# A change to a kernel

A Trainium2 kernel in Tile for eight cores. Each change is traced through the code before it is run; then its result is given, and at the end why.

## The inputs

From the reference program:

~~~python
D_MODEL = 1024
BATCH = 1
SEQ = 2048
DEPTH = 1
D_MIX = D_MODEL
N_GROUPS = 4
GROUP = D_MIX // N_GROUPS
HEAD_DIM = 64
LRU_BLOCKS = GROUP // HEAD_DIM
LRU_BLOCK_DIM = GROUP // LRU_BLOCKS
LRU_CONV = 4
LRU_C = 8.0
SC_CONV = 3
FOX_HEADS = GROUP // HEAD_DIM
NSA_HEADS = GROUP // HEAD_DIM
CMP_LEN = 32
CMP_STRIDE = 16
CMP_HIDDEN = 128
SLC_BLOCK = 64
SLC_TOPK = 16
WINDOW = 512
Q_BLOCK = 128
REL_BUCKETS = 32
REL_MAX_DIST = 128
D_FF = ((8 * D_MODEL // 3 + 255) // 256) * 256
NEG_INF = -1e30
BIG = 1e30
RMS_EPS = 1e-6
C_LRU_X = 0
C_LRU_G = C_LRU_X + GROUP
C_SC_B = C_LRU_G + GROUP
C_SC_C = C_SC_B + GROUP
C_SC_X = C_SC_C + GROUP
C_FOX_Q = C_SC_X + GROUP
C_FOX_K = C_FOX_Q + GROUP
C_FOX_V = C_FOX_K + GROUP
C_FOX_F = C_FOX_V + GROUP
C_NSA_Q = C_FOX_F + FOX_HEADS
C_NSA_KV = C_NSA_Q + GROUP
C_NSA_G = C_NSA_KV + 6 * HEAD_DIM
N_IN = C_NSA_G + 3 * NSA_HEADS
kernel_name = "hymba_style_hybrid_lru_conv_fox_nsa"
~~~

The reference program's inputs, by name, type and shape, before any split over the cores:

~~~text
x: bfloat16 [1, 2048, 1024]
norm_mix: bfloat16 [1, 1024]
w_in: bfloat16 [1, 1024, 2704]
lru_conv_w: bfloat16 [1, 4, 256]
lru_conv_b: bfloat16 [1, 256]
lru_w_gates: bfloat16 [1, 2, 4, 64, 64]
lru_b_gates: bfloat16 [1, 2, 256]
lru_lambda: bfloat16 [1, 256]
sc_conv_w: bfloat16 [1, 3, 256]
fox_f_bias: bfloat16 [1, 4]
fox_qk_norm: bfloat16 [1, 2, 64]
nsa_qk_norm: bfloat16 [1, 4, 64]
nsa_cmp_pos: bfloat16 [1, 2, 32, 64]
nsa_cmp_w1: bfloat16 [1, 2, 32, 64, 128]
nsa_cmp_w2: bfloat16 [1, 2, 128, 64]
nsa_gate_bias: bfloat16 [1, 12]
rel_bias: bfloat16 [32, 4]
out_norm: bfloat16 [1, 4, 256]
w_out: bfloat16 [1, 1024, 1024]
norm_ffn: bfloat16 [1, 1024]
w_gate_up: bfloat16 [1, 1024, 5632]
w_down: bfloat16 [1, 2816, 1024]
~~~

## The kernel

This version passes the check below. Parts that the changes do not touch are left out, as marked.

~~~python
import math
import numpy as np
import ml_dtypes
import concourse.bass as bass
from concourse import mybir
F32 = mybir.dt.float32
F16 = mybir.dt.float16
BF16 = mybir.dt.bfloat16
AF = mybir.ActivationFunctionType
OP = mybir.AluOpType
AX = mybir.AxisListType
DBG = None
SEQ, DM, NIN, DFF = 2048, 1024, 2704, 2816
EPS = 1e-6
MASK = -30000.0
NEG = -1e30
T_COMP, T_CMP, T_LRU, T_SC = 10, 15, 5, 20
ONE2 = float(np.array([0x3C003C00], np.uint32).view(np.float32)[0])
def input_shard_spec():
    return {}
def _bucket(d):
    d = np.maximum(d, 0)
    f = (np.log(np.maximum(d, 1).astype(np.float32) / np.float32(16)) / np.float32(math.log(8.0))
         * np.float32(16)).astype(np.int32)
    return np.where(d < 16, d, np.minimum(16 + f, 31))
def _consts():
    i16 = np.arange(16)
    c32 = np.zeros((8, 128, 144), np.float32)
    cm16 = np.full((8, 128, 80), MASK, np.float16)
    near = np.zeros((8, 33, 32, 128), np.float32)
    k = np.arange(128)
    for c in range(8):
        hm = np.ones(48, np.float32)
        if c == 0:
            hm[0:3] = 0
        c32[c, :48, 0] = hm
        c32[c, :, 1 + c] = 1.0
        for m in range(2):
            p = np.arange(128)
# ... lines 40 to 48 left out
        for jq in range(2):
            for i in range(16):
# ... lines 51 to 54 left out
                for kk in range(128):
                    if ok[kk]:
                        near[c, bk[kk], q, kk] += 1
                        near[c, 31, q, kk] -= 1
                    else:
                        near[c, 32, q, kk] = 1
    oh2 = np.zeros((33, 16, 9), np.float32)
    sh = np.zeros((8, 9, 16, 128), np.float16)
    for u in range(9):
        for i in range(16):
            d = 16 * (u - 1) + i + 1
            if u < 8 and d >= 0:
                oh2[int(_bucket(np.array([d]))[0]), i, u] += 1
                oh2[31, i, u] -= 1
            else:
                oh2[32, i, u] = 1
    for c in range(8):
# ... lines 72 to 76 left out
    E = np.zeros((32, 8, 16, 16), np.float16)
# ... lines 78 to 81 left out
    s = np.arange(32)
    ov = np.zeros((128, 32), np.float32)
    ov[:127] = np.clip(np.minimum(n[:, None] * 16 + 32, s[None] * 64 + 64)
                       - np.maximum(n[:, None] * 16, s[None] * 64), 0, 32)
    tri = (k[:, None] <= k[None, :]).astype(np.float32)
# ... lines 87 to 93 left out
    f32s = np.concatenate([tri, np.ones((128, 128))], 1).astype(np.float32)
    bfs = np.concatenate([bones, np.ones((128, 128)), ov, np.eye(128)], 1).astype(bf)
    qc = np.zeros((4, 1024), np.float16)
    qc[1:4] = -64.0
    one = np.ones((1, 8192), np.float16)
    return dict(qc=qc, one=one, c32=c32, cm16=cm16, near=near.astype(bf), oh2=oh2.reshape(33, 144).astype(bf), sh=sh,
                E=E.reshape(32, 2048), f32s=f32s, bfs=bfs, id16=np.eye(128, dtype=np.float16),
                gsel=gsel.reshape(12, 768).astype(np.float16))
def kernel(tc, ins, outs):
    nc = tc.nc
    V, S, G, T, Y = nc.vector, nc.scalar, nc.gpsimd, nc.tensor, nc.sync
    C = _consts()
    H = {}
    for kname, arr in C.items():
        h = nc.inline_tensor(np.ascontiguousarray(arr), name="hk_" + kname)
        H[kname] = h.ap() if hasattr(h, "ap") and callable(h.ap) else h
    pid = Y.partition_id()
    x = ins["x"]
    out = outs[0]
    GRP = [list(range(8))]
    def dump(name, ap, shape=None, dt=None):
        if DBG is None:
            return
        d = nc.dram_tensor("dbg_" + name, list(ap.shape), ap.dtype)
        DBG[name] = "dbg_" + name
        Y.dma_start(out=d[:], in_=ap)
    def ins_of(r):
        return getattr(r, "ins", None) or getattr(r, "instruction", None) or r
    def act(o, i, f, **kw):
        return S.activation(o, i, f, **kw)
    with tc.sbuf_pool(name="pp", bufs=1) as P, tc.sbuf_pool(name="wr", bufs=5) as W8, \
            tc.sbuf_pool(name="wk", bufs=2) as K, tc.sbuf_pool(name="ov", bufs=1) as OV, \
            tc.psum_pool(name="ps", bufs=1) as PS:
        def ov(off, shape, dt, name):
            return OV.tile(shape, dt, name=name, offset=off)
        def k1(shape, dt=F32, name="w1k"):
            return K.tile(shape, dt, name=name, tag="w1k", bufs=5)
        def sc(dt=F32, n=512):
            return PS.tile([128, n], dt, name="sc", tag="sc", bufs=5)
        def zt(dt=F32, n=512):
            return PS.tile([128, n], dt, name="po", tag="po", bufs=2)
        def mt(dt=F32, n=512):
            return PS.tile([128, n], dt, name="mt", tag="mt", bufs=1)
        S.preload_act_table_set("natural_log_exp_and_others")
        xt = P.tile([128, 2, 1024], BF16, name="xt")
        xh = P.tile([48, 1024], BF16, name="xh", tag="xhp")
# ... lines 140 to 145 left out
        c32 = P.tile([128, 144], F32, name="c32")
        Y.dma_start(out=c32[:], in_=H["c32"][bass.ds(pid, 1), :, :].rearrange("o p f -> (o p) f"))
        prow = P.tile([8, 128], BF16, name="prow")
        S.dma_start(out=prow[0:8, :], in_=ins["norm_mix"][0].rearrange("(k p) -> k p", p=128))
        id16 = P.tile([128, 128], F16, name="id16")
        S.dma_start(out=id16[:], in_=H["id16"])
        bfs = P.tile([128, 416], BF16, name="bfs")
        S.dma_start(out=bfs[:], in_=H["bfs"])
        bones, onesb, ovl, idb = bfs[:, 0:128], bfs[:, 128:256], bfs[:, 256:288], bfs[:, 288:416]
        prw2 = P.tile([6, 128], BF16, name="prw2")
        for hh in range(2):
            cs_ = slice(64 * hh, 64 * hh + 64)
            G.dma_start(out=prw2[0:2, cs_], in_=ins["fox_qk_norm"][0])
            G.dma_start(out=prw2[2:6, cs_], in_=ins["nsa_qk_norm"][0])
        win = ins["w_in"][0].rearrange("(k p) n -> p k n", p=128)
        def w8(eng, loads, shape):
            t = W8.tile([128, 4096], BF16, name="w8")
            n = int(np.prod(shape))
            v = t[:, :n].rearrange("p (a b) -> p a b", a=shape[0])
            for dst, src in loads(v):
                eng.dma_start(out=dst, in_=src)
            return v
        def halves(v, lst, nh=2):
            r = []
            for (a, b, src) in lst:
                kk = src.shape[1]
                for hh in range(nh):
                    sl = slice(hh * kk // nh, (hh + 1) * kk // nh)
                    r.append((v[:, sl, a:b], src[:, sl, :]))
            return r
        wA = w8(Y, lambda v: halves(v, [(256, 512, win[:, :, 1792:2048])], 1), (8, 512))
        wB = w8(Y, lambda v: halves(v, [(4, 400, win[:, :, 2308:2704])], 2), (8, 400))
        Y.dma_start(out=wB[:, :, 0:4], in_=win[:, :, 2048:2052])
        Y.dma_start(out=wA[:, :, 0:256], in_=win[:, :, 1536:1792])
        sh = ov(37632, [9, 16, 128], F16, "sh")
        Y.dma_start(out=sh[:], in_=H["sh"][bass.ds(pid, 1), :, :, :].rearrange("o p a b -> (o p) a b"))
        nearoh = ov(8192, [33, 32, 128], BF16, "nearoh")
        Y.dma_start(out=nearoh[:], in_=H["near"][bass.ds(pid, 1), :, :, :].rearrange("o p a b -> (o p) a b"))
        cm16 = P.tile([128, 80], F16, name="cm16")
        Y.dma_start(out=cm16[:], in_=H["cm16"][bass.ds(pid, 1), :, :].rearrange("o p f -> (o p) f"))
        wC = w8(Y, lambda v: halves(v, [(256, 512, win[:, :, 2052:2308])], 1), (8, 512))
        Y.dma_start(out=wC[:, :, 0:256], in_=win[:, :, 1280:1536])
        posr = P.tile([32, 2, 64], BF16, name="posr")
        G.dma_start(out=posr[:], in_=ins["nsa_cmp_pos"][0].rearrange("s l d -> l s d"))
        fb = P.tile([1, 4], BF16, name="fb")
        G.dma_start(out=fb[:], in_=ins["fox_f_bias"][0:1, :])
        prw3 = P.tile([38, 128], BF16, name="prw3")
        def rows(r0, n, src):
            G.dma_start(out=prw3[r0:r0 + n, :], in_=src)
        rows(16, 2, ins["lru_conv_b"][0].rearrange("(t p) -> t p", p=128))
        rows(18, 4, ins["lru_b_gates"][0].rearrange("g (t p) -> (g t) p", p=128))
        rows(22, 2, ins["lru_lambda"][0].rearrange("(t p) -> t p", p=128))
        rows(24, 8, ins["lru_conv_w"][0].rearrange("k (t p) -> (k t) p", p=128))
        rows(32, 6, ins["sc_conv_w"][0].rearrange("k (t p) -> (k t) p", p=128))
        rows(0, 8, ins["norm_ffn"][0].rearrange("(k p) -> k p", p=128))
        rows(8, 8, ins["out_norm"][0].rearrange("g (t p) -> (g t) p", p=128))
        rel2 = P.tile([33, 4], BF16, name="rel2")
        V.memset(rel2[32:33, :], MASK)
        G.dma_start(out=rel2[0:32, :], in_=ins["rel_bias"][:, :])
        oh2 = P.tile([33, 16, 9], BF16, name="oh2")
        G.dma_start(out=oh2[:].rearrange("p a b -> p (a b)"), in_=H["oh2"])
        w2t = P.tile([128, 2, 64], BF16, name="w2t")
        G.dma_start(out=w2t[:], in_=ins["nsa_cmp_w2"][0].rearrange("s m d -> m s d"))
        gb = P.tile([1, 12], BF16, name="gb")
        G.dma_start(out=gb[:], in_=ins["nsa_gate_bias"][0:1, :])
        lwg = P.tile([128, 2, 2, 128], BF16, name="lwg")
        V.memset(lwg[:], 0.0)
        lws = ins["lru_w_gates"][0].rearrange("g (t b) i j -> b i g t j", b=2)
        for b in range(2):
            for g in range(2):
                G.dma_start(out=lwg[64 * b:64 * b + 64, g, :, 64 * b:64 * b + 64], in_=lws[b, :, g])
        gsel = P.tile([12, 768], F16, name="gsel")
        Y.dma_start(out=gsel[:], in_=H["gsel"])
        f32s = P.tile([128, 256], F32, name="f32s")
        Y.dma_start(out=f32s[:], in_=H["f32s"])
        tri, onesf = f32s[:, 0:128], f32s[:, 128:256]
        Kf = P.tile([128, 4, 8, 256], F16, name="Kf", tag="kf")
        Ks = P.tile([128, 8, 256], F16, name="Ks", tag="ks")
        Kw = P.tile([128, 8, 256], F16, name="Kw", tag="kw")
        Qf = P.tile([128, 4, 256], F16, name="Qf")
        Qs = P.tile([128, 4, 256], F16, name="Qs")
        Qw = P.tile([128, 4, 256], F16, name="Qw")
        UL = P.tile([128, 8, 64], F32, name="UL")
        CL = P.tile([128, 8, 64], F32, name="CL")
        LO = 29440
        epsc = P.tile([128, 1], F32, name="epsc")
        V.memset(epsc[:], EPS)
        for hh in range(2):
            V.memset(Kf[64:128, 2 * hh:2 * hh + 2].rearrange("p a b c -> p (a b c)").bitcast(F32), 0.0)
        onec = P.tile([128, 1], F32, name="onec")
        V.memset(onec[:], 1.0)
        xnT = ov(24576, [128, 8, 304], F16, "xnT")
        rr = P.tile([128, 4], F32, name="rr")
        junk = K.tile([128, 1024], BF16, name="junk", tag="ptw", bufs=2)
        ss = P.tile([128, 4], F32, name="ss")
        xs = ov(29440, [128, 3, 1024], F16, "xs")
        jv = K.tile([128, 1024], BF16, name="junkv", tag="ptw", bufs=2)
        V.scalar_tensor_tensor(jv[:], xt[:, 0, :], 1.0, xt[:, 0, :], OP.mult, OP.mult, accum_out=ss[:, 0:1])
        act(junk[:], xt[:, 1, :], AF.Square, accum_out=ss[:, 1:2])
        for m in range(2):
            act(rr[:, m:m + 1], ss[:, m:m + 1], AF.Ln, scale=1.0 / DM, bias=epsc[:])
            act(rr[:, m:m + 1], rr[:, m:m + 1], AF.Exp, scale=-0.5)
            V.tensor_scalar(xs[:, m, :], xt[:, m, :], rr[:, m:m + 1], None, OP.mult)
        pp_ = mt(BF16, 1024)
        T.transpose(pp_[:, 0:8], prow[0:8, :], idb[:8, :8])
        g1 = P.tile([128, 8], F32, name="g1")
        V.tensor_copy(g1[:], pp_[:, 0:8])
        for kp in range(4):
            pt = sc(F16, 1024)
# ... lines 255 to 270 left out
        def zmm(ps, wv, c0, n=256, cw=128):
            for k in range(8):
                mm = T.matmul(ps, lhsT=wv[:, k, c0:c0 + cw], rhs=xnT[:, k, 0:n], start=(k == 0), stop=(k == 7))
            return mm
        lo, hi = slice(0, 64), slice(64, 128)
        def qknorm(ps, nt, gain, outs_, perm=False):
            pv = ps[:].rearrange("p (t x) -> p t x", t=2)[:, 0:nt, :]
            sq = K.tile([128, 2, 256], BF16, name="sq")
            act(sq[:, 0:nt, :], pv, AF.Square)
            st = zt()
            T.matmul(st[:, 0:256 * nt], lhsT=bones, rhs=sq[:, 0:nt, :], start=True, stop=True)
            ri = K.tile([128, 2, 256], F32, name="ri")
            rf = ri[:, 0:nt, :].rearrange("p a b -> p (a b)")
            act(rf, st[:, 0:256 * nt], AF.Ln, scale=1.0 / 64, bias=epsc[:])
            act(rf, rf, AF.Exp, scale=-0.5)
            for (dst, t, r) in outs_:
                if perm:
                    V.scalar_tensor_tensor(dst.rearrange("p (i j) -> p j i", j=16),
                                           pv[r, t].rearrange("p (j i) -> p j i", i=16), gain[r],
                                           ri[r, t].rearrange("p (j i) -> p j i", i=16), OP.mult, OP.mult)
                else:
                    V.scalar_tensor_tensor(dst, pv[r, t], gain[r], ri[r, t], OP.mult, OP.mult)
        pp_ = mt(BF16, 1024)
        T.transpose(pp_[:, 0:6], prw2[:], idb[:6, :6])
        gq = P.tile([128, 4], F32, name="gq")
        V.tensor_scalar(gq[:, 0:1], pp_[:, 0:1], 0.125, None, OP.mult)
        V.tensor_copy(gq[:, 1:2], pp_[:, 1:2])
        V.tensor_scalar(gq[:, 2:3], pp_[:, 2:3], 0.125, None, OP.mult)
        V.tensor_copy(gq[0:64, 3:4], pp_[0:64, 4:5])
        V.tensor_copy(gq[64:128, 3:4], pp_[64:128, 5:6])
        kcn = P.tile([64, 1], F32, name="kcn")
        V.tensor_copy(kcn[:], pp_[0:64, 3:4])
        kfs = ov(LO + 6144, [64, 4, 256], F16, "kfs")
        ksw = P.tile([64, 2, 256], F16, name="ksw")
        vtk = P.tile([128, 2, 392], F16, name="vtk")
        kvx = P.tile([128, 16, 18], F16, name="kvx")
        for m in range(2):
            ps = sc()
            ts = slice(128 * m, 128 * m + 128)
            for k in range(8):
                T.matmul(ps[:, 0:256], lhsT=xnT[:, k, ts], rhs=wA[:, k, 256:512], start=(k == 0), stop=(k == 7))
# ... lines 312 to 321 left out
            fl = K.tile([128, 2, 4], F32, name="fl")
# ... lines 323 to 327 left out
        ps = sc()
# ... lines 329 to 333 left out
        ps = sc()
# ... lines 335 to 338 left out
        ps = sc()
        for t in range(2):
            mm_nq = zmm(ps[:, 256 * t:256 * t + 256], wC, 256 + 128 * t)
        qknorm(ps, 2, gq[:, 2:3], [(Qs[0:64, 2 * t + r, :], t, (lo, hi)[r]) for t in range(2) for r in range(2)])
        VLs = [ov(50176 + 6272 * m, [128, 8, 392], F16, "VL%d" % m) for m in range(2)]
        with tc.collective(replica_groups=GRP, shared_outs=[VLs[0][:], VLs[1][:], Kf[0:64], Kw[0:64]], sems=3) as cc:
            s1, s2, s3 = cc.sems
# ... lines 346 to 355 left out
        ET = mybir.EngineType
        man = tc.manual_schedule(engines={ET.PE, ET.Activation, ET.DVE, ET.SP})
        man.__enter__()
        NBW = P.tile([128, 4, 80], F16, name="NBW")
        V.memset(NBW[:, :, 32:64], 0.0)
        pn = sc()
        for q in range(32):
            T.matmul(pn[:, 4 * q:4 * q + 4], lhsT=nearoh[:, q, :], rhs=rel2[:], start=True, stop=True)
        V.tensor_copy(NBW[:, :, 0:32], pn[:, 0:128].rearrange("p (q h) -> p h q", h=4))
        V.tensor_copy(NBW[:, :, 64:80], cm16[:, 64:80].unsqueeze(1).to_broadcast([128, 4, 16]))
        for (t_, r0) in ((Qw, 64), (Kw, 64), (Qf, 64), (Qs, 96), (Ks, 96)):
            v_ = t_[r0:128]
            v_ = v_.rearrange("p a b c -> p (a b c)") if len(v_.shape) == 4 else v_.rearrange("p a b -> p (a b)")
            G.memset(v_.bitcast(F32), 0.0)
        Y.dma_start(out=Ks[64:96].rearrange("p a b -> p (a b)"), in_=H["E"])
# ... lines 371 to 377 left out
        with tc.issue_after(trig):
            wD = w8(G, lambda v: halves(v, [(0, 512, win[:, :, 0:512])]), (8, 512))
            w1t = W8.tile([128, 4096], BF16, name="w8")[:].rearrange("p (l m) -> p l m", m=128)
            w1s = ins["nsa_cmp_w1"][0].rearrange("s l d m -> s d l m")
            for s in range(2):
                G.dma_start(out=w1t[64 * s:64 * s + 64], in_=w1s[s])
        mark = {}
        clock = [0]
        def flat(t):
            return t.rearrange("p a b -> p (a b)")
        def ready(name, lag=1):
            return name in mark and clock[0] >= mark[name] + lag
        def until(name, lag=1):
            while not ready(name, lag):
                yield
        def at(t_):
            while clock[0] < t_:
                yield
        def setm(name):
            mark[name] = clock[0]
        def sig_steps(v):
            V.tensor_scalar(v, v, 1e30, 1.0, OP.min, OP.add)
            yield
            act(v, v, AF.Ln)
            act(v, v, AF.Exp, scale=-1.0)
            yield
        def gelu_steps(dst, xv_, n, off):
            w = ov(off, [128, n], F32, "ge%d" % off)
            act(w[:], xv_, AF.Square)
            yield
            V.scalar_tensor_tensor(w[:], w[:], 1.0 / 0.044715, xv_, OP.add, OP.mult)
            yield
            act(w[:], w[:], AF.Exp, scale=-2.0 * math.sqrt(2.0 / math.pi) * 0.044715)
            yield
            yield from sig_steps(w[:])
            V.tensor_mul(dst, xv_, w[:])
        mixed = P.tile([128, 8, 256], F16, name="mixed")
        def group_norm(g, y):
            sq = k1([128, 2, 256], BF16)
            act(flat(sq[:]), flat(y), AF.Square)
            yield
            st = sc()
            for t in range(2):
                T.matmul(st[:, 0:256], lhsT=onesb, rhs=sq[:, t, :], start=(t == 0), stop=(t == 1))
            yield
            ri = k1([128, 256])
            act(ri[:], st[:, 0:256], AF.Ln, scale=1.0 / 256, bias=epsc[:])
            act(ri[:], ri[:], AF.Exp, scale=-0.5)
            yield
            for t in range(2):
                V.scalar_tensor_tensor(mixed[:, 2 * g + t, :], y[:, t, :], og[:, 2 * g + t:2 * g + t + 1], ri[:],
                                       OP.mult, OP.mult)
        pf = P.tile([128, 40], F32, name="pf")
        g2, og, lcb = pf[:, 0:8], pf[:, 8:16], pf[:, 16:18]
        lcw, scw = pf[:, 24:32], pf[:, 32:38]
        nbg = P.tile([128, 4], F32, name="nbg")
        kap = P.tile([128, 4, 2], F32, name="kap")
        lam = pf[:, 22:24]
        dcv = ov(LO + 16384, [128, 2, 4, 128], BF16, "dcv")
        dsc = ov(LO + 18432, [128, 2, 3, 128], BF16, "dsc")
        def params():
            pp_ = mt(BF16, 1024)
            T.transpose(pp_[:, 0:38], prw3[:], idb[:38, :38])
            pq_ = sc(BF16, 1024)
            T.transpose(pq_[:, 0:32], posr[:].rearrange("p a b -> p (a b)"), idb[:32, :32])
            V.tensor_copy(pf[:, 0:38], pp_[:, 0:38])
            V.tensor_scalar(nbg[:], pf[:, 18:22], -1.0, None, OP.mult)
            V.tensor_copy(kvx[:, :, 16:18].rearrange("p l a -> p a l"), pq_[:, 0:32].rearrange("p (a l) -> p a l", a=2))
            for t in range(2):
                for k in range(4):
                    G.tensor_scalar(dcv[:, t, k, :], idb, lcw[:, 2 * k + t:2 * k + t + 1], None, OP.mult)
            for t in range(2):
                for k in range(3):
                    G.tensor_scalar(dsc[:, t, k, :], idb, scw[:, 2 * k + t:2 * k + t + 1], None, OP.mult)
            yield
            act(kap[:, 0, :], lam, AF.Abs)
            act(kap[:, 0, :], kap[:, 0, :], AF.Exp, scale=-1.0)
            act(kap[:, 0, :], kap[:, 0, :], AF.Ln, bias=onec[:])
            yield
            V.tensor_scalar(kap[:, 1, :], lam, -1.0, 0.0, OP.mult, OP.max)
            V.tensor_add(kap[:, 0, :], kap[:, 0, :], kap[:, 1, :])
            V.tensor_scalar(kap[:, 1, :], kap[:, 0, :], -8.0, None, OP.mult)
            setm("pf")
            yield
        def fox_q():
            ps = sc()
            zmm(ps[:, 0:256], wC, 0)
            yield
            zmm(ps[:, 256:512], wC, 128)
            pv = ps[:].rearrange("p (t x) -> p t x", t=2)
            yield
            sq = K.tile([128, 2, 256], BF16, name="sq")
            act(sq[:], pv, AF.Square)
            st = mt()
            T.matmul(st[:], lhsT=bones, rhs=sq[:], start=True, stop=True)
            yield
            ri = K.tile([128, 2, 256], F32, name="ri")
            act(flat(ri[:]), st[:], AF.Ln, scale=1.0 / 64, bias=epsc[:])
            act(flat(ri[:]), flat(ri[:]), AF.Exp, scale=-0.5)
            yield
            for t in range(2):
                for r, r_ in enumerate((lo, hi)):
                    V.scalar_tensor_tensor(Qf[0:64, 2 * t + r, :], pv[r_, t], gq[r_, 0:1], ri[r_, t], OP.mult, OP.mult)
                yield
            setm("Qf")
        fac = [P.tile([128, 2, 256], F16, name="gf%d" % b) for b in range(3)]
        def gates():
            gts = P.tile([12, 256], F16, name="gts")
            gtf = P.tile([12, 256], F32, name="gtf")
            ps = sc()
            for hh in range(2):
                T.matmul(ps[0:12, 128 * hh:128 * hh + 128], lhsT=gb[:], rhs=onesb[0:1, :], start=(hh == 0), stop=False)
            for k in range(8):
                T.matmul(ps[0:12, 0:256], lhsT=wB[:, k, 388:400], rhs=xnT[:, k, 0:256], start=False, stop=(k == 7))
            yield
            act(gtf[:], ps[0:12, 0:256], AF.Exp, scale=-1.0)
            yield
            V.tensor_scalar(gtf[:], gtf[:], 1e30, 1.0, OP.min, OP.add)
            yield
            act(gtf[:], gtf[:], AF.Ln)
            act(gts[:], gtf[:], AF.Exp, scale=-1.0)
            yield
            for b in (2, 0, 1):
                pg = sc()
                for hp_ in range(2):
                    T.matmul(pg[:, 256 * hp_:256 * hp_ + 256], lhsT=gsel[:, 256 * b + 128 * hp_:256 * b + 128 * hp_ + 128],
                             rhs=gts[:], start=(hp_ == 0), stop=(hp_ == 1))
                yield
                V.tensor_copy(flat(fac[b][:]), pg[:])
            setm("gates")
            yield
        Va = ov(0, [128, 16, 6, 128], F16, "Va")
        G.memset(Va[:, :, :, 64:128].bitcast(F32).rearrange("p a b c -> p (a b) c"), ONE2)
        zer = P.tile([128, 128], F16, name="zer")
        V.memset(zer[:], 0.0)
        def values():
            lg = P.tile([128, 16, 4], F32, name="lg")
            for v0, v1 in ((4, 6), (0, 4)):
                for m in range(2):
                    if v0 == 0:
                        V.tensor_copy(lg[:, 8 * m:8 * m + 8, :], VLs[m][:, :, 384:392].bitcast(F32))
                    V.tensor_copy(Va[:, 8 * m:8 * m + 8, v0:v1, 0:64],
                                  VLs[m][:, :, 64 * v0:64 * v1].rearrange("p j (v d) -> p j v d", d=64))
                    if v0 == 0:
                        yield
                if v0:
                    setm("Va")
                    yield
            pl = mt()
            T.matmul(pl[:, 0:64], lhsT=tri, rhs=lg[:].rearrange("p j h -> p (j h)"), start=True, stop=True)
            T.matmul(pl[:, 64:128], lhsT=onesf, rhs=lg[:].rearrange("p j h -> p (j h)"), start=True, stop=True)
            cs3 = P.tile([128, 4, 64], F32, name="cs3")
            zz, tot, inc, cw = cs3[:, 0, :], cs3[:, 1, :], cs3[:, 2, :], cs3[:, 3, :]
            V.memset(zz, 1.0)
            V.memset(zz.rearrange("p (h j) -> p h j", j=16)[:, :, 0:1], 0.0)
            yield
            V.tensor_copy(tot.rearrange("p (h j) -> p j h", j=16), pl[:, 64:128].rearrange("p (j h) -> p j h", h=4))
            V.tensor_tensor_scan(inc, zz, tot, 0.0, OP.mult, OP.add)
            V.tensor_sub(inc, inc, tot)
            V.tensor_tensor(cw.rearrange("p (j h) -> p j h", h=4), pl[:, 0:64].rearrange("p (j h) -> p j h", h=4),
                            inc.rearrange("p (h j) -> p j h", j=16), OP.add)
            V.tensor_scalar(cw, cw, 1.0 / 64, None, OP.mult)
            yield
            c3 = P.tile([128, 16, 4, 3], F16, name="c3")
            cwv = cw.rearrange("p (j h) -> p j h", h=4)
            V.tensor_copy(c3[:, :, :, 0], cwv)
            V.tensor_tensor(cwv, cwv, c3[:, :, :, 0], OP.subtract)
            V.tensor_copy(c3[:, :, :, 1], cwv)
            V.tensor_tensor(cwv, cwv, c3[:, :, :, 1], OP.subtract)
            V.tensor_copy(c3[:, :, :, 2], cwv)
            yield
            cT = ov(50176, [12, 8, 16, 16], F16, "cT")
            for jh in range(2):
                pcc = sc(F16, 1024)
                for j in range(8):
                    T.transpose(pcc[0:12, 128 * j:128 * j + 128], c3[:, 8 * jh + j].rearrange("p h t -> p (h t)"), id16[:])
                (V.tensor_copy if jh == 0 else S.copy)(
                    cT[:, :, :, 8 * jh:8 * jh + 8].rearrange("p r i j -> p j r i"),
                    pcc[0:12, :].rearrange("p (j r i) -> p j r i", r=8, i=16))
                yield
            for h in range(4):
                Y.dma_start(out=Kf[65:68, h, :, :], in_=cT[3 * h:3 * h + 3].rearrange("p r i j -> p r (i j)"))
            setm("crow")
        ULs = P.tile([128, 64], F32, name="ULs")
        hb = P.tile([128, 2], F32, name="hb")
        BT = P.tile([128, 4, 16, 16], F16, name="BT")
        late = {}
        yb = ov(LO + 8192, [128, 2, 256], F32, "yb")
        def kv_in():
            ps = sc()
            zmm(ps[:, 0:256], wB, 4)
            yield
            V.tensor_copy(kvx[:, :, 0:16].rearrange("p l j -> p j l"), ps[:, 0:256].rearrange("p (j l) -> p j l", l=16))
            setm("kvx")
            yield
        def comp():
            pus = [mt(), sc()]
            for hf in range(2):
                for l in range(16):
                    for s in range(2):
                        r = slice(64 * s, 64 * s + 64)
                        T.matmul(pus[s][:, 18 * hf:18 * hf + 18], lhsT=w1t[r, 16 * hf + l, :],
                                 rhs=kvx[r, l, :], start=(l == 0), stop=(l == 15))
                if hf == 0:
                    yield
            for s in range(2):
                pu = pus[s]
                V.tensor_copy(ULs[:, 32 * s:32 * s + 32].rearrange("p (a j) -> p a j", a=2),
                              pu[:, 0:36].rearrange("p (a j) -> p a j", a=2)[:, :, 0:16])
                V.tensor_copy(hb[:, s:s + 1], pu[:, 16:17])
                V.tensor_tensor(hb[:, s:s + 1], hb[:, s:s + 1], pu[:, 35:36], OP.add)
            with tc.collective(replica_groups=GRP, shared_outs=[UL[:], Ks[0:64]], sems=2) as cc:
                s0, s4 = cc.sems
                n0 = cc.remote_dma_broadcast_einops(UL[:], ULs[:], remote_sem=s0, repeat="R p f -> S p R f")
                n4 = cc.remote_dma_broadcast_einops(Ks[0:64], ksw[:, 0, :], remote_sem=s4, repeat="R p f -> S p R f")
                trig2 = cc.last_trigger.ins
                cc.wait_inc(s0, n0, acquire=[UL[:]])
                cc.wait_inc(s4, n4, acquire=[Ks[0:64]])
            with tc.issue_after(trig2):
                late["wE"] = w8(G, lambda v: halves(v, [(0, 512, win[:, :, 512:1024])]), (8, 512))
                late["wF"] = w8(G, lambda v: halves(v, [(0, 256, win[:, :, 1024:1280])], 1), (8, 256))
            hold = P.tile([1, 8], F32, name="hold")
            Y.dma_start(out=hold[:], in_=UL[0:1, 0, 0:8])
            wos = ins["w_out"][0].rearrange("(k p) n -> p k n", p=128)
            late["wo"] = [w8(Y, lambda v, i=i: halves(v, [(0, 512, wos[:, :, 512 * i:512 * i + 512])]), (8, 512))
                          for i in range(2)]
            yield
        def bias_cmp():
            pn = sc()
# ... lines 607 to 609 left out
            tsb = P.tile([9, 4, 16], F16, name="tsb")
            V.tensor_copy(tsb[:].rearrange("p h i -> p i h"), pn[0:9, 0:64].rearrange("p (i h) -> p i h", h=4))
            yield
            for jh in range(2):
# ... lines 614 to 617 left out
                yield
                (V.tensor_copy if jh == 0 else S.copy)(
                    BT[:, :, 8 * jh:8 * jh + 8, :].rearrange("p h j i -> p j h i"),
                    pb[:].rearrange("p (j h i) -> p j h i", h=4, i=16))
            setm("BT")
            yield
        yd = P.tile([128, 2, 256], F32, name="yd")
        yc = P.tile([128, 2, 256], F32, name="yc")
        def fin_act(po, clamp=False):
            rs = K.tile([64, 512], F32, name="rs", bufs=2)
            if clamp:
                V.tensor_scalar(rs[:], po[64:128, :], 1e-30, None, OP.max)
                act(rs[:], rs[:], AF.Ln)
            else:
                act(rs[:], po[64:128, :], AF.Ln)
            act(rs[:], rs[:], AF.Exp, scale=-1.0)
            return rs
        def fin_dve(po, rs, kind, hp):
# ... lines 636 to 645 left out
            if kind == "w":
                G.tensor_tensor(yd[:, hp, :], tmp[:], f_[:, hp, :], OP.mult)
            else:
                tm2 = k1([128, 256])
                G.tensor_tensor(tm2[:], tmp[:], f_[:, hp, :], OP.mult)
                G.tensor_tensor(yd[:, hp, :], yd[:, hp, :], tm2[:], OP.add)
        def cmp_steps():
            kcT = P.tile([64, 128], F16, name="kcT")
            vca = P.tile([128, 128], BF16, name="vca")
            V.memset(vca[:, 64:128], 1.0)
            hd = K.tile([128, 2, 16, 8], F32, name="hd", bufs=1)
# ... lines 657 to 663 left out
            hg = K.tile([128, 256], F16, name="hg", bufs=1)
# ... lines 665 to 670 left out
            sq = K.tile([64, 128], BF16, name="sqc", bufs=1)
            act(sq[:], pk[0:64, 0:128], AF.Square)
            kct = K.tile([64, 128], F32, name="kct", bufs=1)
# ... lines 674 to 679 left out
            ric = K.tile([64, 128], F32, name="ric", bufs=1)
# ... lines 681 to 687 left out
            pcT = P.tile([128, 4, 256], BF16, name="pcT", tag="xhp")
            pc = ov(54272, [128, 8, 128], BF16, "pc")
            nm = K.tile([128, 8], F32, name="nm", bufs=1)
            sm = K.tile([128, 8], F32, name="sm", bufs=1)
            for m in range(2):
                ts = slice(128 * m, 128 * m + 128)
                ps = sc()
                for h in range(4):
# ... lines 696 to 722 left out
            im = K.tile([128, 3, 64], F32, name="im", bufs=1)
            im8 = K.tile([128, 8, 32], F32, name="im8", bufs=1)
# ... lines 725 to 731 left out
            m8 = K.tile([128, 2, 2, 8], F32, name="m8", bufs=1)
# ... lines 733 to 737 left out
            sn = K.tile([128, 64], F16, name="sn", bufs=1)
# ... lines 739 to 758 left out
        xr = P.tile([128, 2, 16, 19], F16, name="xr")
        ga = ov(LO, [128, 2, 256], F32, "ga")
        ya = ov(LO + 2048, [128, 2, 256], F32, "ya")
        hl = ov(LO + 4096, [128, 2, 256], F32, "hl")
        Ac = ov(LO + 6144, [128, 2, 256], F32, "Ac")
        th = ov(LO + 8192, [128, 2, 2, 256], F32, "th")
        aa = ov(LO + 12288, [128, 2, 2, 256], F32, "aa")
        xc = P.tile([128, 2, 256], F16, name="xc")
        def lru1():
# ... lines 768 to 814 left out
            CLs = P.tile([128, 64], F32, name="CLs")
# ... lines 816 to 821 left out
        def carry():
            yield from until("comp", 0)
            with tc.collective(replica_groups=GRP, shared_outs=[CL[:]], sems=1) as cc:
                (s0,) = cc.sems
                n0 = cc.remote_dma_broadcast_einops(CL[:], late["CLs"][:], remote_sem=s0, repeat="R p f -> S p R f")
                cc.wait_inc(s0, n0, acquire=[CL[:]])
            setm("CL")
        def lru_gate():
            ps = sc()
            zmm(ps[:, 0:256], wD, 256)
            yield
            zmm(ps[:, 256:512], wD, 384)
            yield
            act(flat(ga[:]), ps[:], AF.Copy)
            yield
            yield from gelu_steps(flat(ga[:]), flat(ga[:]), 512, 57472)
            yield
        def short_conv():
            wE, wF = late["wE"], late["wF"]
            for t in range(2):
# ... lines 842 to 844 left out
                cs = K.tile([128, 304], F32, name="cs", bufs=1)
# ... lines 846 to 849 left out
                u = K.tile([128, 16, 19], F16, name="u", bufs=1)
# ... lines 851 to 869 left out
        def lru_finish():
            yield from until("CL", 3)
            for t in range(2):
                ah = K.tile([128, 2, 129], F32, name="ah", bufs=1)
# ... lines 874 to 876 left out
                hp = K.tile([128, 136], F32, name="hp", bufs=1)
# ... lines 878 to 880 left out
                hs = K.tile([128, 16, 8], F32, name="hs", bufs=1)
                V.tensor_tensor(hs[:], hp[:, 0:128].rearrange("p (j r) -> p j r", r=8),
                                c32[:, 1:9].unsqueeze(1).to_broadcast([128, 16, 8]), OP.mult)
                hin = K.tile([128, 16], F32, name="hin", bufs=1)
# ... lines 885 to 899 left out
        TILES = dict(w=((0, 1, 2), (3, 4, 5), (6, 7, 8), (9, 10, 11), (12, 13, 14, 15)),
                     f=((0,), (1,), (2,), (3,), (4,), (5,), (6,), (7, 13, 14, 15), (8, 9), (10, 11, 12)))
        TILES["s"] = TILES["f"]
        MR = dict(f=64, s=96, w=64)
        units = [(kd, hp) for kd in ("w", "f", "s") for hp in range(2)]
        def layout(kind, blocks):
            o, r = 0, []
            for j in blocks:
                W = min(80, 256 - 16 * j) if kind == "w" else 256 - 16 * j
                r.append((j, o, W))
                o += 2 * W
            return r, o
        def scores(kind, hp, blocks, ps):
            lay, tot = layout(kind, blocks)
            hs = slice(2 * hp, 2 * hp + 2)
            mm = []
            if kind == "w" and blocks[0] < 12:
                mm.append((ps[:, 0:480].rearrange("p (b x) -> p b x", b=3), id16[:],
                           NBW[:, hs, :].rearrange("p h x -> p (h x)").unsqueeze(1).to_broadcast([128, 3, 160])))
            for (j, o, W) in lay:
                v = ps[:, o:o + 2 * W].rearrange("p (h x) -> p h x", h=2)
                if kind == "f":
                    for hh in range(2):
                        mm.append((v[:, hh, :], Kf4[:, 2 * hp + hh, j, :], Qf[:, 2 * hp + hh, 16 * j:256]))
                else:
                    mm.append((v, (Ks4 if kind == "s" else Kw4)[:, j, :], Qk[kind][:, hs, 16 * j:16 * j + W]))
            for (j, o, W) in lay:
                v = ps[:, o:o + 2 * W].rearrange("p (h x) -> p h x", h=2)
# ... lines 928 to 937 left out
        def defer(d, fn):
            later.append((clock[0] + d, fn))
        def p1_stream():
            for ui, (kind, hp) in enumerate(units):
                need = dict(w=[], f=["Qf", "crow"], s=["sel"])[kind]
                for n_ in need:
                    yield from until(n_, 3 if n_ == "crow" else 1)
                M = K.tile([128, 2, 256], F16, name="M", bufs=3)
                if kind == "w":
                    V.memset(M[:].rearrange("p a b -> p (a b)").bitcast(F32), NEG2)
                for blocks in TILES[kind]:
                    ps = sc()
                    lay, tot = scores(kind, hp, blocks, ps)
                    for (j, o, W) in lay:
                        v = ps[:, o:o + 2 * W].rearrange("p (h x) -> p h x", h=2)
                        mv = M[:, :, 16 * j:16 * j + W]
                        if j == 0 and kind != "w":
                            V.tensor_copy(flat(M[:]), ps[:])
                        else:
                            V.tensor_tensor(mv, v, mv, OP.max)
                    yield
                defer(0, lambda M=M, ui=ui: max_a(M, ui))
        def max_a(M, ui):
            kind, hp = units[ui]
            pt = mt(F16, 1024)
            for e in range(4):
                T.transpose(pt[:, 128 * e:128 * e + 128], M[:, e // 2, 128 * (e % 2):128 * (e % 2) + 128], id16[:])
            nm = K.tile([128, 4], F16, name="nm2", bufs=3)
            def b():
                V.tensor_reduce(nm[:], pt[:, 0:512].rearrange("p (e k) -> p e k", e=4), AX.X, OP.max, negate=True)
                defer(1, c)
            def c():
                for e in range(4):
                    T.transpose(pt[0:1, 512 + 128 * e:640 + 128 * e], nm[:, e:e + 1], id16[:])
                defer(1, d)
            def d():
                S.copy(Qk[kind][MR[kind]:MR[kind] + 1, 2 * hp:2 * hp + 2, :].rearrange("p a b -> p (a b)"),
                       pt[0:1, 512:1024])
                setm("max%d" % ui)
            defer(1, b)
        def p2_stream():
            for ui, (kind, hp) in enumerate(units):
                yield from until("max%d" % ui)
                yield from until("Va")
                po = PS.tile([128, 512], F32, name="po", tag="po", bufs=2)
                pov = po[:].rearrange("p (h x) -> p h x", h=2)
                tl = TILES[kind]
                for bi, blocks in enumerate(tl):
                    ps = sc()
                    lay, tot = scores(kind, hp, blocks, ps)
                    pt = K.tile([128, 512], F16, name="pt2", bufs=4)
                    act(pt[:, 0:tot], ps[:, 0:tot], AF.Exp)
                    defer(2, lambda *a, lay=lay, pt=pt, bi=bi, po=po, pov=pov, kind=kind, hp=hp, ui=ui, n=len(tl):
                          pv(lay, pt, bi, po, pov, kind, hp, ui, n))
                    yield
        def pv(lay, pt, bi, po, pov, kind, hp, ui, n):
            first = bi == 0
            if kind == "w" and first:
                T.matmul(po[:], lhsT=zer[:], rhs=Va[:, 0:4, 5, :], start=True, stop=False)
                first = False
            for x_, (j, o, W) in enumerate(lay):
                last = bi == n - 1 and x_ == len(lay) - 1
                r_ = pt[:, o:o + 2 * W].rearrange("p (h x) -> p h x", h=2)
                if kind == "f":
                    for hh in range(2):
                        T.matmul(pov[:, hh, 16 * j:256], lhsT=Va[:, j, 2 * hp + hh, :], rhs=r_[:, hh, :],
                                 start=(first and hh == 0), stop=(last and hh == 1))
                else:
                    T.matmul(pov[:, :, 16 * j:16 * j + W], lhsT=Va[:, j, 4 if kind == "s" else 5, :], rhs=r_,
                             start=first, stop=last)
                first = False
            if bi == n - 1:
                def fa():
                    rs = fin_act(po)
                    defer(1, lambda: fd(rs))
                def fd(rs):
                    fin_dve(po, rs, kind, hp)
                    setm("fin_%s%d" % (kind, hp))
                defer(1, fa)
        def chain(*gs):
            for g_ in gs:
                yield from g_()
        def w_until(name, lag):
            return lambda: until(name, lag)
        def w_at(t_):
            return lambda: at(t_)
        def comp_done():
            setm("comp")
            yield
        def until_pf():
            yield from until("pf")
        def gnc():
            yield from until("fin_f1")
            yield from group_norm(2, yc[:])
            dump("yc", yc[:])
        lanes = [chain(values), chain(gates),
                 chain(params, fox_q, bias_cmp, kv_in, w_at(T_COMP), comp, comp_done, w_at(T_CMP), cmp_steps),
                 chain(w_at(T_LRU), until_pf, lru1, lru_gate, carry, w_at(T_SC), short_conv, lru_finish, gnc)]
        p1, p2 = p1_stream(), p2_stream()
        def step(g_):
            if g_ is None:
                return None
            try:
                next(g_)
                return g_
            except StopIteration:
                return None
        while p1 is not None or p2 is not None or later or any(l_ is not None for l_ in lanes):
            due = [f_ for (t_, f_) in later if t_ <= clock[0]]
            later[:] = [q_ for q_ in later if q_[0] > clock[0]]
            for f_ in due:
                f_()
            p1 = step(p1)
            p2 = step(p2)
            lanes = [step(l_) for l_ in lanes]
            clock[0] += 1
        for _ in group_norm(3, yd[:]):
            pass
        man.__exit__(None, None, None)
        dump("yd", yd[:])
        dump("mixed", mixed[:])
        wo = late["wo"]
        wgs = ins["w_gate_up"][0].rearrange("(k p) n -> p k n", p=128)
        wg = [w8(Y, lambda v, f=f: halves(v, [(0, 256, wgs[:, :, 256 * f:256 * f + 256]),
                                                      (256, 512, wgs[:, :, DFF + 256 * f:DFF + 256 * f + 256])]),
                 (8, 512)) for f in range(11)]
        wds = ins["w_down"][0].rearrange("(f p) n -> p f n", p=128)
        wd = [w8(Y, lambda v, nh=nh, d=d: halves(v, [(0, 512, wds[:, 8 * d:min(22, 8 * d + 8), 512 * nh:512 * nh + 512])]),
                 (min(22, 8 * d + 8) - 8 * d, 512)) for nh in range(2) for d in range(3)]
        junk = K.tile([128, 1024], BF16, name="junk2", tag="ptw", bufs=2)
        x1 = ov(16384, [128, 2, 1024], F32, "x1")
        xs = ov(29440, [128, 3, 1024], F16, "xs2")
        s2 = P.tile([128, 2], F32, name="s2")
        xn2 = P.tile([128, 8, 256], F16, name="xn2", tag="ks")
        for m in range(2):
# ... lines 1073 to 1091 left out
        dump("x1", x1[:])
        hT = ov(50176, [128, 22, 256], BF16, "hT")
        for f in range(11):
            for ff in range(2):
                ps = sc()
                for k in range(8):
                    T.matmul(ps[:, 0:256], lhsT=wg[f][:, k, 128 * ff:128 * ff + 128], rhs=xn2[:, k, :], start=(k == 0),
                             stop=(k == 7))
                pu = sc()
                for k in range(8):
                    T.matmul(pu[:, 0:256], lhsT=wg[f][:, k, 256 + 128 * ff:256 + 128 * ff + 128], rhs=xn2[:, k, :],
                             start=(k == 0), stop=(k == 7))
                sg = k1([128, 256])
                act(sg[:], ps[:, 0:256], AF.Silu)
                V.tensor_tensor(hT[:, 2 * f + ff, :], sg[:], pu[:, 0:256], OP.mult)
        fin = P.tile([128, 2, 1024], BF16, name="fin", tag="kw")
        og_ = [P.tile([128, 8, 2, 512], BF16, name="og0", tag="kf"), ov(0, [128, 8, 2, 512], BF16, "og1")]
        ov_ = out[0].rearrange("(m j c i) d -> m j c i d", m=2, c=8, i=16)
        for nh in range(2):
            n_ = slice(512 * nh, 512 * nh + 512)
            for m in range(2):
                pd = zt()
# ... lines 1114 to 1122 left out
                for R in range(8):
                    (Y if R % 2 else S).dma_start(out=ov_[m, :, R, :, n_], in_=og_[m][:, R, nh, :])
~~~

## The check

Each version is built for the chip and then run in the instruction-level simulator with its race detector on. The run must end, and the outputs must be finite and agree with the reference within bounds. A version can fail by a data race, a semaphore race, a deadlock, NaN or inf, wrong values, a read of memory that it has not written, or a refusal by the build. The simulator fills memory that was never written with NaN and refuses most reads of bytes that still belong to an earlier tile. Tile gives a tile its slot at its first write; tiles of one tag take their slots in the order in which the code first writes them, while other ready work may be reordered; a deadlock over slots is found when the kernel is built.

## Change 1, to the kernel above

~~~diff
--- before.py
+++ after.py
@@ -14,7 +14,7 @@
 EPS = 1e-6
 MASK = -30000.0
 NEG = -1e30
-T_COMP, T_CMP, T_LRU, T_SC = 10, 15, 5, 20
+T_COMP, T_CMP, T_LRU, T_SC, T_P1 = 10, 15, 5, 20, 3
 ONE2 = float(np.array([0x3C003C00], np.uint32).view(np.float32)[0])
 def input_shard_spec():
     return {}
@@ -179,7 +179,7 @@
         Y.dma_start(out=wA[:, :, 0:256], in_=win[:, :, 1536:1792])
         sh = ov(37632, [9, 16, 128], F16, "sh")
         Y.dma_start(out=sh[:], in_=H["sh"][bass.ds(pid, 1), :, :, :].rearrange("o p a b -> (o p) a b"))
-        nearoh = ov(8192, [33, 32, 128], BF16, "nearoh")
+        nearoh = ov(41728, [33, 32, 128], BF16, "nearoh")
         Y.dma_start(out=nearoh[:], in_=H["near"][bass.ds(pid, 1), :, :, :].rearrange("o p a b -> (o p) a b"))
         cm16 = P.tile([128, 80], F16, name="cm16")
         Y.dma_start(out=cm16[:], in_=H["cm16"][bass.ds(pid, 1), :, :].rearrange("o p f -> (o p) f"))
@@ -228,6 +228,8 @@
         UL = P.tile([128, 8, 64], F32, name="UL")
         CL = P.tile([128, 8, 64], F32, name="CL")
         LO = 29440
+        Va = ov(0, [128, 16, 6, 128], F16, "Va")
+        G.memset(Va[:, :, :, 64:128].bitcast(F32).rearrange("p a b c -> p (a b) c"), ONE2)
         epsc = P.tile([128, 1], F32, name="epsc")
         V.memset(epsc[:], EPS)
         for hh in range(2):
@@ -506,8 +508,6 @@
                 V.tensor_copy(flat(fac[b][:]), pg[:])
             setm("gates")
             yield
-        Va = ov(0, [128, 16, 6, 128], F16, "Va")
-        G.memset(Va[:, :, :, 64:128].bitcast(F32).rearrange("p a b c -> p (a b) c"), ONE2)
         zer = P.tile([128, 128], F16, name="zer")
         V.memset(zer[:], 0.0)
         def values():
@@ -1030,8 +1030,9 @@
             yield from until("fin_f1")
             yield from group_norm(2, yc[:])
             dump("yc", yc[:])
-        lanes = [chain(values), chain(gates),
-                 chain(params, fox_q, bias_cmp, kv_in, w_at(T_COMP), comp, comp_done, w_at(T_CMP), cmp_steps),
+        lanes = [chain(fox_q, values),
+                 chain(gates, bias_cmp),
+                 chain(params, kv_in, w_at(T_COMP), comp, comp_done, w_at(T_CMP), cmp_steps),
                  chain(w_at(T_LRU), until_pf, lru1, lru_gate, carry, w_at(T_SC), short_conv, lru_finish, gnc)]
         p1, p2 = p1_stream(), p2_stream()
         def step(g_):
@@ -1047,7 +1048,7 @@
             later[:] = [q_ for q_ in later if q_[0] > clock[0]]
             for f_ in due:
                 f_()
-            p1 = step(p1)
+            p1 = step(p1) if clock[0] >= T_P1 else p1
             p2 = step(p2)
             lanes = [step(l_) for l_ in lanes]
             clock[0] += 1
~~~

### Trace

1. The hunks, in order.
   - `T_P1 = 3` is a new clock constant.
   - `nearoh` moves from OV offset 8192 to 41728.
   - `Va` (offset 0) and its `G.memset` of ones move up, ahead of `epsc`; the old lines go.
   - Lane 1 becomes `chain(fox_q, values)` and lane 2 `chain(gates, bias_cmp)`. Lane 3 loses `fox_q` and `bias_cmp`. This moves uses of PSUM tags `mt` (1 slot) and `sc` (5 slots).
   - `p1` steps only from clock 3, which moves `max_a`, another `mt` user.

2. Does the new `nearoh` collide?
   - It has 32·128·2 = 8192 bytes per partition: 41728 to 49920.
   - `sh` is 37632 + 4096 = 41728, so it ends exactly there. `VL0` begins at 50176.
   - `aa` (41728 to 45824), `dcv` (45824 to 47872) and `dsc` (47872 to 49408) do overlap it. The only printed readers of `nearoh` are the 32 matmuls into `pn`, issued before the lanes start. `dcv` and `dsc` are written in `params`, so GpSimd waits on PE work already queued ahead. No cycle arises there.

3. Early `Va`: 16·6·128·2 = 24576 bytes, 0 to 24576, ending where `xnT` starts. With `nearoh` gone from 8192, no printed early tile lies in the range. The memset fills columns 64:128 and `values` fills 0:64. It is an SBUF write on GpSimd, which is legal. This closes on the printed offsets.

4. Is `sh` still read before `th` (37632 to 41728) takes its bytes?
   - `gates` yields at clocks 0, 1, 2, 3, 4, 5, 6 and 7, so `bias_cmp` starts at 8.
   - Before the change, `params` took 0 to 2 and `fox_q` 3 to 8, so it started at 9.
   - `lru1` starts at clock 5 in both versions. The body of `bias_cmp` is partly left out, but it moves one clock earlier, away from the hazard.

5. `mt` users in the old timing.
   - `values` wrote `pl` at clock 3 and read it at 4.
   - `p1` ran w0 at clocks 0 to 4 and deferred at 5. `max_a` therefore ran at 6, `b` at 7, `c` at 8 and `d` at 9.
   - `fox_q` wrote `st` at 5, and its ACT read at 6 needs nothing from later PE work.
   - The w1 `max_a` occupied 11 to 14. `comp` came at 15 at the earliest. No holder was interrupted by a PE write that its own completion needed.

6. Lane 1 in the new timing.
   - `fox_q`: first `zmm` at 0, second at 1, `st = mt()` at 2, its ACT read at 3, DVE steps at 4 and 5, `setm("Qf")` at 6.
   - `values` starts in that same step at 6. Its `(4, 6)` pass yields once, at 6. The `(0, 4)` pass yields at 7 and 8.
   - At clock 9 it executes `pl = mt()` and `T.matmul(pl[:, 0:64], lhsT=tri, ...)`. Its reads come at clock 10.

7. `p1` in the new timing.
   - The five tuples of `TILES["w"]` yield at 3, 4, 5, 6 and 7; `need` is empty, so there is no extra wait.
   - The resume at 8 runs `defer(0, ...)`, storing (8, fn). The due list for clock 8 was already taken, so `max_a(M, 0)` runs at 9, before the lanes.
   - It takes `pt = mt(F16, 1024)` and issues four transposes. `b` (DVE reduce) comes at 10, `c` (PE transposes into `pt[0:1, 512...]`) at 11, and `d` (`S.copy` from `pt`) at 12.

8. Do `pt` and `pl` conflict?
   - Both carry `tag="mt", bufs=1`. The PE order at clock 9 is: `pt` transposes, then the `pl` matmul.
   - The `pl` matmul is that tile's first write, so it needs the slot `pt` holds. That slot is free only after `d`'s copy at 12.
   - `d` reads what `c`'s transposes write at 11, on PE behind the `pl` matmul. `tc.manual_schedule(engines={ET.PE, ET.Activation, ET.DVE, ET.SP})` keeps PE in written order, so `c` cannot move ahead.
   - The cycle is `pl` matmul → release of `pt` → `d` → `c` → `pl` matmul.

9. Could the old `st` overlap excuse this one? There the outstanding access was only an ACT read with its input ready. Here the outstanding access includes a PE write queued behind the blocked PE instruction. The cases differ.

10. Other `mt` use: lane 3 now runs `kv_in` at 3 and 4 and `comp` at 10, where `pus = [mt(), sc()]` also falls inside `pt`'s span of 9 to 12. It would close the same kind of cycle. `comp` reads `kvx`, written at 4, so its data is in place.

11. Weighing: the offset moves close on their byte ranges and reader order. The single `mt` slot is requested by `pl` in the middle of `max_a`'s four-step life, on an engine with fixed order, for every schedule. The build is expected to find the slot cycle before any simulation; the left-out lines do not alter these clock counts.

Verdict before the run: it deadlocks (chance of passing: 4 in 100).

### Result

The version deadlocked.

~~~text
concourse.bass_interp.DeadlockException: Deadlock detected!
Tile mt_721 (needed by I-722, InstMatmult from kernel.py::527) is waiting for a slot of tag 'mt' (without tag= or offset=, a tile's tag is its name) of pool 'ps' (bufs=1); all of that tag's slots are held by mt_707.
If the tiles on a line above must be live at the same time, raise bufs= for their tag or give some of them another tag.
Core 0, ins I-723, InstMatmult from kernel.py::528 deadlocked waiting for instruction I-722, InstMatmult from kernel.py::527 to start in instruction I-723
Core 0, ins I-730, InstMatmult from kernel.py::783 deadlocked waiting for instruction I-723, InstMatmult from kernel.py::528 to start in instruction I-730
Core 0, ins I-731, InstMatmult from kernel.py::783 deadlocked waiting for instruction I-730, InstMatmult from kernel.py::783 to start in instruction I-731
Core 0, ins I-734, InstMatmult from kernel.py::934 deadlocked waiting for instruction I-731, InstMatmult from kernel.py::783 to start in instruction I-734
Core 0, ins I-734, InstMatmult from kernel.py::934 deadlocked waiting for instruction I-730, InstMatmult from kernel.py::783 to start in instruction I-734
Core 0, ins I-735, InstMatmult from kernel.py::934 deadlocked waiting for instruction I-734, InstMatmult from kernel.py::934 to start in instruction I-735
Core 0, ins I-736, InstMatmult from kernel.py::934 deadlocked waiting for instruction I-735, InstMatmult from kernel.py::934 to start in instruction I-736
Core 0, ins I-736, InstMatmult from kernel.py::934 deadlocked waiting for instruction I-734, InstMatmult from kernels/tile_own_8
~~~

## Trying a fix

Step 8 found it: I-722 (line 527) is the `tri` matmul into `pl`, mt_721; the holder mt_707 is `max_a`'s `pt`; I-723 is the `onesf` matmul. Step 10's `comp` repeats it. Splitting `pt` into two `sc` tiles frees `mt`; `comp` at 14 follows `crow`'s SP loads. The message is cut.

~~~diff
--- before.py
+++ after.py
@@ -15,5 +15,5 @@
 MASK = -30000.0
 NEG = -1e30
-T_COMP, T_CMP, T_LRU, T_SC, T_P1 = 10, 15, 5, 20, 3
+T_COMP, T_CMP, T_LRU, T_SC, T_P1 = 14, 15, 5, 20, 3
 ONE2 = float(np.array([0x3C003C00], np.uint32).view(np.float32)[0])
 def input_shard_spec():
@@ -960,5 +960,5 @@
         def max_a(M, ui):
             kind, hp = units[ui]
-            pt = mt(F16, 1024)
+            pt = sc(F16, 1024)
             for e in range(4):
                 T.transpose(pt[:, 128 * e:128 * e + 128], M[:, e // 2, 128 * (e % 2):128 * (e % 2) + 128], id16[:])
@@ -968,10 +968,11 @@
                 defer(1, c)
             def c():
+                pr = sc(F16, 1024)
                 for e in range(4):
-                    T.transpose(pt[0:1, 512 + 128 * e:640 + 128 * e], nm[:, e:e + 1], id16[:])
-                defer(1, d)
-            def d():
+                    T.transpose(pr[0:1, 128 * e:128 * e + 128], nm[:, e:e + 1], id16[:])
+                defer(1, lambda: d(pr))
+            def d(pr):
                 S.copy(Qk[kind][MR[kind]:MR[kind] + 1, 2 * hp:2 * hp + 2, :].rearrange("p a b -> p (a b)"),
-                       pt[0:1, 512:1024])
+                       pr[0:1, 0:512])
                 setm("max%d" % ui)
             defer(1, b)
~~~

With `max_a` off `mt`, `pl` holds that slot over clocks 9 and 10 and `comp` over 14 and 15. Each `sc` tile of `max_a` is read one clock after its transposes and gets no later PE write. PSUM stays at eight banks. The risk is a sixth live `sc` tile where left-out lines of `lru1` or `cmp_steps` hold several; with the early lanes finished by then, five slots likely suffice. Chance of passing: 77 in 100.

The patched version passed the check.

The run confirms the patch as a whole, in the check and not on a chip; no hunk was tested alone. It cures the fault: `max_a` no longer asks for `mt`. It gives up `comp` at clock 10, though `pl` is read there before `comp` takes the slot. "with the early lanes finished by then" fails for the first unit: its `sc` tiles span 9 to 12, `values` runs to 14.

## Why change 1 failed

While a tag has no free slot, the first write of a new tile must not stand, on an engine kept in written order, ahead of work on that engine that freeing a slot still needs. Here that work is a later write to the holder itself. The rule comes from the message and from `manual_schedule` over PE together. Before the change only timing protected these lines: `pl` had been read at clock 4, before `pt` was first taken at 6. The second cycle, in `comp`, was reached by no run.

On a chip. The build stops while the instructions are being ordered, so no program exists and nothing reaches a chip.

The trace in hindsight. Steps 6 to 8 decided it, and recounting the yields gives the same clocks. Step 9 rightly separates the older overlap of `st` and `pt`, where only an ACT read remained. Step 10 names a second cycle in `comp`; the patched version removes it by taking `max_a` off `mt`, and moves `comp` to 14 besides. Step 4 rests on left-out lines of `bias_cmp` and `lru1` for the uses of `sh` and `th`, and step 3 on printed offsets only. The deadlock left both untested; the patched version keeps those moves and passed, which bears them out for the check.

To carry over. When work moves between lanes under a manual schedule, recount the clock of every first write to a one-slot PSUM tag. No such write may stand ahead of PE work that the holder's release still needs.
